# A change to a kernel

A Trainium2 kernel in Tile. Each change is traced through the code before it is run; then its result is given, and at the end why.

## The inputs

From the reference program:

~~~python
D_MODEL = 1024
BATCH = 1
SEQ = 512
DEPTH = 1
CHUNK = 64
GMLP_BLOCK = 128
GMLP_WIDTH = D_MODEL
GMLP_GROUPS = 8
GMLP_GROUP_DIM = GMLP_WIDTH // GMLP_GROUPS
MLSTM_HEADS = 4
MLSTM_HEAD_DIM = 256
MLSTM_WIDTH = MLSTM_HEADS * MLSTM_HEAD_DIM
CONV_K = 4
FFN_DIM = 4 * D_MODEL
EPS = 1e-6
OFF_U = 0
OFF_V = OFF_U + GMLP_WIDTH
OFF_Q = OFF_V + GMLP_WIDTH
OFF_K = OFF_Q + MLSTM_WIDTH
OFF_MV = OFF_K + MLSTM_WIDTH
OFF_O = OFF_MV + MLSTM_WIDTH
OFF_I = OFF_O + MLSTM_WIDTH
OFF_F = OFF_I + MLSTM_HEADS
OFF_GA = OFF_F + MLSTM_HEADS
OFF_GB = OFF_GA + D_MODEL
IN_COLS = OFF_GB + D_MODEL
_first_inputs = first_inputs
_narrow_inputs = first_inputs
DEPTH_2 = 2
HEAD_DIM = 64
A_HEADS = 4
DILATED_PATTERNS = ((128, 1), (512, 4), (2048, 16))
WIN_BLOCK = 64
B_HEADS = 8
MLA_Q_LORA = 384
MLA_KV_LORA = 256
MLA_NOPE = 64
MLA_ROPE = 32
MLA_V = 64
ROPE_THETA = 10000.0
C_HEADS = 4
DIFF_QK = 32
DIFF_V = 64
D_FF = 2816
QUERY_BLOCK = 128
NEG_INF = -1e30
def setup_inputs(seed=0):
    out = dict(first_inputs(seed))
    for name, value in second_inputs(seed + 1).items():
        if name != "x":
            out[name + "_2"] = value
    return out
def setup_inputs(seed=0):
    import zlib
    import numpy as np
    out = dict(_drawn_inputs(seed))
    spreads = {}
    factors = {'conv_b': 6.487,
     'ffn1_norm_2': 8.0,
     'mix_norm_2': 8.0,
     'mla_q_norm_2': 8.0,
     'mla_w_uq_2': 5.788,
     'mla_kv_norm_2': 8.0,
     'diff_lambda_q1_2': 8.0,
     'diff_lambda_k1_2': 8.0,
     'diff_lambda_q2_2': 8.0,
     'diff_lambda_k2_2': 8.0,
     'diff_head_norm_2': 41.789,
     'ffn2_norm_2': 8.0,
     'final_norm_2': 8.061}
    for name, (base, spread) in spreads.items():
        noise = np.random.default_rng([zlib.crc32(name.encode()), seed]).standard_normal(out[name].shape)
        drawn = base * np.exp(spread * noise) if base else spread * noise
        out[name] = __import__('jax').numpy.asarray(drawn.astype(out[name].dtype))
    for name, factor in factors.items():
        out[name] = (out[name] * factor).astype(out[name].dtype)
    return out
~~~

## The kernel

This version passes the check below. Parts that the changes do not touch are left out, as marked.

~~~python
import functools
import math
from contextlib import ExitStack
import numpy as np
import concourse.bass as bass
import concourse.tile as tile
from concourse import mybir
from concourse._compat import with_exitstack
F32 = mybir.dt.float32
F32R = mybir.dt.float32r
I32 = mybir.dt.int32
AF = mybir.ActivationFunctionType
# ... lines 13 to 15 left out
P = 128
T = 512
NT = 4
D = 1024
KT = 8
EPS = 1e-6
NEG = -1e30
SLOT = 1032
CYCLE = 1 / 2400.0
FF1 = 4096
FF2 = 2816
NF2 = FF2 // P
PAR = {}
_n = 0
for _name, _w in [
    ("norm1", 8), ("norm2", 8), ("final1", 8), ("ffn1n0", 8), ("ffn1n1", 8), ("mixn0", 8), ("mixn1", 8),
    ("ffn2n0", 8), ("ffn2n1", 8), ("final2", 8), ("bada", 48), ("convw", 64), ("convb", 16), ("hng", 8),
    ("qn0", 3), ("qn1", 3), ("kvn0", 2), ("kvn1", 2), ("dhn0", 1), ("dhn1", 1), ("gbi", 1), ("gbf", 1),
    ("lam0", 128), ("lam1", 128),
]:
    PAR[_name] = (_n, _n + _w)
    _n += _w
NPAR = _n
CST = {}
_n = 0
for _name, _w in [("ident", 128), ("mrot", 128), ("g", 896), ("bones", 2), ("inv", 1), ("ph", 1),
                  ("p2h", 1), ("p2l", 1)]:
    CST[_name] = (_n, _n + _w)
    _n += _w
NCST = _n
FM1 = []
for _h in range(4):
    FM1 += [("q", 2 * _h), ("q", 2 * _h + 1), ("k", 2 * _h), ("k", 2 * _h + 1)]
    if _h:
        FM1 += [("o", 2 * _h), ("o", 2 * _h + 1), ("gb", 2 * _h), ("gb", 2 * _h + 1)]
for _g in range(8):
    FM1 += [("u", _g), ("ga", _g)]
FM1_AT = {k: i for i, k in enumerate(FM1)}
FM2 = ["aq0", "aq1", "ak0", "ak1", "cq0", "cq1", "cq2", "ckv0", "ckv1", "kpe", "dq0", "dq1", "dk0", "dk1"]
FM2_AT = {k: i for i, k in enumerate(FM2)}
TWO_PI = 2.0 * math.pi
CW1 = 6.28125
CW2 = float(np.float32(np.frombuffer(np.uint32(
    np.frombuffer(np.float32(TWO_PI - CW1).tobytes(), np.uint32)[0] & 0xFFFFF000).tobytes(), np.float32)[0]))
CW3 = float(np.float32(TWO_PI - CW1 - CW2))
# ... lines 61 to 69 stand in the diff
HEAD = (1.5, 1.0, 2.3, 2.0, 0.6)
ADA0 = 31.0
GATE = (3.0, 3.0, 1.5, 2.0, 1.5)
NORM = (3.6, 0.4, 1.6, 1.5, 1.2)
INV = (2.5, 1.5)
CHAIN = (4.0, 4.0, 3.3, 4.5)
END = (2.0, 1.0)
EARLY = 4
XLP = (0, 1, 2, 3, 4)
POOL1 = ("q",)
POOL2 = (True, True, False, 3)
POOLK = (0, 2, 5)
DUP = ("avav", "avvv")
QUADRANTS = ((0, 1, 2), (1, 2, 0), (2, 0, 1), (3, 0, 1))
WBUFS = (4, 2, 5, 3)
SLOTS = 24
EXTRA = 7
CHUNKS = (5, 5, 4, 4, 4)
PLAIN = 5
PAIRS = ((0, 1), (2,), (3,), (), ())
H = T // 2
ORDERED = {"start": ("PE", "DVE", "Activation", "SP"), "rest": ("PE",), "gmlp": (), "heads": (), "mix": ("PE",),
           "ffn": ("PE",), "end": ("PE",)}
LAM_INIT = [0.8 - 0.6 * math.exp(-0.3 * l) for l in range(2)]
SLOPES = [2.0 ** (-(i + 1)) for i in range(8)]
class Chain:
    def __init__(self, net, gen):
        self.net, self.gen, self.at, self.done = net, gen, net.t, False
        net.chains.append(self)
        self.run()
    def run(self):
        while not self.done and self.at <= self.net.t:
            self.step()
    def step(self):
        try:
            self.at = self.net.t + next(self.gen)
        except StopIteration:
            self.done = True
            self.net.chains.remove(self)
    def finish(self):
        while not self.done:
            self.step()
def drain(gen):
    while True:
# ... lines 114 to 117 left out
class Net:
    def __init__(self, ctx, tc, a):
# ... lines 120 to 123 left out
        self.wp = pool("weights", 3)
        self.big = pool("big", SLOTS)
        self.tp = pool("tmp", 7)
        self.sp = pool("small", 4)
# ... lines 128 to 130 left out
        self.small = "t"
# ... lines 132 to 153 left out
    def slot(self, name, dt=F32R, extra=False):
        return (self.extra if extra else self.big).tile([P, SLOT], dt, name=name, tag="extra" if extra else "slot", bufs=EXTRA if extra else SLOTS)
# ... lines 156 to 163 left out
        return self.sp.tile([P, n], F32, name=name, tag=tag or f"tiny{n}", **({"bufs": bufs} if bufs else {}))
    def spend(self, us):
        self.t += us
        for c in list(self.chains):
            c.run()
    def in_order(self, phase):
        return self.tc.manual_schedule(engines={getattr(mybir.EngineType, e) for e in ORDERED[phase]}) if ORDERED[phase] else ExitStack()
    def bank(self, tag, name):
        tag = self.small if tag == "small" else tag
        return self.ps.tile([P, T], F32, name=name, tag=tag, bufs=self.psb[tag])
    def split(self, hi, lo, src, pool=False):
        self.nc.scalar.activation(hi, src, AF.Copy)
        (self.nc.gpsimd if pool else self.nc.vector).tensor_tensor(lo, src, hi.bitcast(F32), op=ALU.subtract)
    def split_scaled(self, hi, lo, src, col):
        self.nc.scalar.activation(hi, src, AF.Copy, scale=col)
        self.nc.vector.scalar_tensor_tensor(lo, src, col, hi.bitcast(F32), op0=ALU.mult, op1=ALU.subtract)
    def load_weights(self, src, f):
        raw = self.wp.tile([P, 1024], F32, name="wraw", tag="wraw", bufs=WBUFS[0])
        with self.tc.issue_after(self.last_load.ins) if self.last_load else ExitStack():
            self.last_load = self.nc.sync.dma_start(out=raw[:, :f], in_=src[:, :f])
# ... lines 184 to 192 left out
    def weights(self, src, nk, n, pool=False):
        return self.split_weights(self.load_weights(src, nk * n), nk, n, pool)
# ... lines 195 to 209 left out
    def act_slots(self, name, nk, extra=0):
        out = []
        for i in range(nk):
            s = self.slot(f"{name}{i}", extra=i < extra)[:, :1024].rearrange("p (s t) -> p s t", s=2)
            out.append((s[:, 0], s[:, 1]))
# ... lines 215 to 221 left out
    def split_mod(self, hi, lo, src, rb, scale, shift):
        nc = self.nc
        t = self.tmp("xr")
        nc.vector.scalar_tensor_tensor(t, src, scale, rb, op0=ALU.mult, op1=ALU.mult)
# ... lines 226 to 239 left out
    def tok_sum(self, acc, rows=P, what=None, n=1):
        ps = self.bank("small", "toksum")
        what = self.ones[:, 0:1] if what is None else what
# ... lines 243 to 245 left out
    def g_bcast(self, f8, name, out=None, tag="small", keep=False, tiles=range(NT)):
# ... lines 247 to 261 left out
        if out is None:
            out = self.sp.tile([P, T], F32, name=name, tag="rb", bufs=3)
        nc.scalar.activation(out, pb, AF.Copy)
        return out
    def g_bcast4(self, r, name, **k):
# ... lines 267 to 270 left out
        return (yield from self.g_bcast(f8, name, **k))
    def sq_acc(self, acc, src, first, scale=None):
        nc = self.nc
        if first:
            nc.scalar.activation(acc, src, AF.Square, **({"scale": scale} if scale is not None else {}))
            return
        t = self.tmp("sq")
        nc.scalar.activation(t, src, AF.Square, **({"scale": scale} if scale is not None else {}))
# ... lines 279 to 281 left out
    def start(self):
# ... lines 283 to 334 left out
        rb = drain(bc)
        for k in range(KT):
            (xh, xl), shift, t = xs[k], self.mod[:, k:k + 1], self.tmp("xr")
            wh, wl = self.split_weights(ww[k], 5, P, pool=True)
            nc.vector.scalar_tensor_tensor(t, x[:, k], sc1[k], rb, op0=ALU.mult, op1=ALU.mult)
# ... lines 340 to 379 left out
    def g_gates(self, ps):
# ... lines 381 to 430 left out
        for j in range(NT):
# ... lines 432 to 434 left out
            for i in range(j + 1, NT):
                tot = b[:, i * P - 1:i * P]
                o = self.tiny("off", 1, tag="off", bufs=4)[:4]
                if off is None:
# ... lines 439 to 455 left out
    def fm1(self, key):
        out = self.bank("g", f"{key[0]}{key[1]}")
        self.gemm_fm(out, self.weights(self.a["w1f"][FM1_AT[key]], KT, P, pool=key[0] in POOL1), self.xs)
        return out
    def tm_proj(self, src, tag, name, xs):
        banks = [self.bank(tag, name + "a"), self.bank(tag, name + "b")]
        outs = [banks[j // 2][:, (j % 2) * 256:(j % 2) * 256 + 256] for j in range(NT)]
        us = [self.weights(src[i], 4, 256) for i in range(2)]
# ... lines 464 to 472 left out
    def g_mlstm(self, h, qk, v, gates):
        nc = self.nc
        while not gates.done:
# ... lines 476 to 504 left out
        def weigh(J, w, sc):
# ... lines 506 to 510 left out
            pj.append((hi, lo))
# ... lines 512 to 522 left out
        for I in range(NT):
# ... lines 524 to 543 left out
        rs = yield from self.g_rsqrt(var, 1.0, NT)
        nc.vector.tensor_tensor(rs, rs, den, op=ALU.mult)
        yield HEAD[2]
        for I in range(NT):
# ... lines 548 to 557 left out
    def ogate(self, kk, o=None, gb=None):
        nc = self.nc
        nc.scalar.activation(self.yb[kk], self.fm1(("o", kk)) if o is None else o, AF.Sigmoid)
        t = self.tmp("sgb")
        nc.scalar.activation(t, self.fm1(("gb", kk)) if gb is None else gb, AF.Sigmoid)
# ... lines 563 to 572 left out
    def block1_in(self):
# ... lines 574 to 583 left out
        for h in range(4):
# ... lines 585 to 590 left out
            heads.append(Chain(self, self.g_mlstm(h, qk, self.mv(h), gates)))
# ... lines 592 to 606 left out
        norm = Chain(self, self.g_layernorm(v, lng, lnb))
        mg = self.act_slots("mg", KT)
        mixed = []
        def mixing(g, u):
            while not norm.done or (g and not mixed[g - 1].done):
# ... lines 612 to 625 left out
        for g in range(8):
# ... lines 627 to 631 left out
            mixed.append(Chain(self, mixing(g, u)))
# ... lines 633 to 637 left out
    def g_layernorm(self, v, gain, shift):
# ... lines 639 to 646 left out
        rs = yield from self.g_rsqrt(st[:, :, 1:2].rearrange("p j n -> p (j n)"), 1.0, NT)
# ... lines 648 to 655 left out
    def block1_rest(self, mg):
# ... lines 657 to 664 left out
        for n in range(KT):
            o = self.bank("g", "wo")
            self.gemm_fm(o, self.weights(a["w1o"][n], KT, P), mg)
# ... lines 668 to 670 left out
        norm = self.norm(acc)
        xs = self.act_slots("xm", KT)
        def modulated():
            while norm.rb is None:
                yield 0.5
            for k in range(KT):
                self.split_mod(xs[k][0], xs[k][1], x[:, k], norm.rb, s2[:, k:k + 1], mod[:, 24 + k:25 + k])
# ... lines 678 to 682 left out
        for half in range(2):
            hid = self.act_slots("hid", 16, EXTRA)
            def evacuate(i, o, shifted):
                t = self.tmp("relu")
                if shifted is None:
                    nc.scalar.activation(t, o, AF.Relu)
                else:
                    norm.finish()
                    c = self.tiny("ffc", 1, bufs=4)
                    nc.vector.tensor_reduce(c, shifted, axis=AX.X, op=ALU.add)
                    nc.vector.tensor_tensor(t, o, norm.rb, op=ALU.mult)
# ... lines 694 to 696 left out
            late = []
            for i in range(16):
                o, w, shifted = self.bank("g", "ff1"), self.weights(a["w1a"][16 * half + i], KT, P), None
                if half == 0 and i < EARLY:
                    self.gemm_fm(o, w, xp)
                    ps = self.bank("small", "ffc")
# ... lines 703 to 710 left out
                late.append((i, o, shifted))
                if shifted is None or len(late) > 1:
                    evacuate(*late.pop(0))
            while late:
                evacuate(*late.pop(0))
            if half:
                nx = self.act_slots("x2", KT)
            for n in range(KT):
                o = self.bank("g", "ff2")
                for i in range(2):
                    self.gemm_fm(o, self.weights(a["w1b"][half, n, i], KT, P), hid, 8 * i, i == 0, i == 1)
# ... lines 722 to 726 left out
        def gen():
# ... lines 728 to 730 left out
            r = yield from self.g_rsqrt(p0, 1.0 / D, NT)
# ... lines 732 to 734 left out
            rr = yield from self.g_rsqrt(r2, 1.0 / D, NT)
            nc.vector.tensor_tensor(rr, rr, r, op=ALU.mult)
            yield 0.4
            box.rb = yield from self.g_bcast4(rr, "rb2")
            box.rbx = yield from self.g_bcast4(r, "rbx")
            yield 70.0
            yield from self.g_tables()
        box = Chain(self, gen())
        box.rb = box.rbx = None
        box.gain = fgn
        return nx, box
    def residual(self, n, o, scale, nx, gain, acc):
        nc, x = self.nc, self.x
        if scale is None:
# ... lines 749 to 751 left out
        if nx is not None:
            self.split_scaled(nx[n][0], nx[n][1], x[:, n], self.par(gain, n))
        self.sq_acc(acc, x[:, n], n == 0)
    def norm(self, acc, keep=None):
        def gen():
# ... lines 757 to 760 left out
            box.r = yield from self.g_rsqrt(ps, 1.0 / D, NT, tag=keep)
            box.rb = yield from self.g_bcast4(box.r, "rb")
        box = Chain(self, gen())
        box.r = box.rb = None
# ... lines 765 to 792 left out
    def g_block_weights(self, raw):
# ... lines 794 to 798 left out
        def part(names, src):
# ... lines 800 to 802 left out
            self.split(hi, lo, src)
# ... lines 804 to 855 left out
    def ffn(self, xs, norm, which, gain):
# ... lines 857 to 860 left out
        gains = norm.gain if which == 0 else self.par(("ffn1n0", "ffn2n0", "ffn1n1", "ffn2n1")[which], 0, KT)
        half = self.halves("xhalf", 4)
        def operands(k):
            t = [self.tmp("xr"), self.tmp("xr")]
            for i, kk in enumerate((k, k + 4)):
                nc.vector.scalar_tensor_tensor(t[i], x[:, kk], gains[:, kk:kk + 1], norm.rb, op0=ALU.mult, op1=ALU.mult)
            acts.append(self.sums_of(*t, next(half), False))
# ... lines 868 to 871 left out
        class Plain:
# ... lines 873 to 876 left out
            def prepare(me, raw):
                out = []
                for r in raw:
                    out.append(self.split_weights(r, KT, P))
                    yield
                return out
            def run(me, w, between):
                og, ou = self.bank("g", "gate"), self.bank("g", "up")
                for n, (o, u) in enumerate(((og, w[1]), (ou, w[0]))):
                    for k, _ in enumerate(self.g_gemm(o, u, xs)):
                        if k % 3 == 2:
                            between()
                while norm.rb is None:
                    norm.step()
                t, u = self.tmp("t"), self.tmp("u")
                nc.vector.tensor_tensor(t, og, norm.rb, op=ALU.mult)
                nc.scalar.activation(t, t, AF.Silu)
                nc.vector.tensor_tensor(u, ou, norm.rb, op=ALU.mult)
                nc.vector.tensor_tensor(t, t, u, op=ALU.mult)
                keep(me.i, t)
                for k in PAIRS[me.i]:
                    operands(k)
        class Up:
# ... lines 900 to 904 left out
            def run(me, w, between):
                t, u = self.tmp("t"), self.tmp("u")
                def on(what, o):
                    if what == "e1":
                        nc.scalar.activation(t[:, :H], o, AF.Copy)
                    elif what == "g1":
                        nc.scalar.activation(u[:, H:], o, AF.Copy)
                    elif what == "e2":
                        nc.scalar.activation(u[:, :H], o, AF.Copy)
                    elif what == "f":
                        nc.vector.tensor_tensor(t[:, :H], o, t[:, :H], op=ALU.add)
                        nc.scalar.activation(t[:, :H], t[:, :H], AF.Silu)
                    elif what == "g2":
                        nc.vector.tensor_tensor(u[:, :H], o, u[:, :H], op=ALU.add)
                    elif what == "e3":
                        nc.vector.tensor_tensor(u[:, H:], o, u[:, H:], op=ALU.add)
                    else:
                        nc.scalar.activation(t[:, H:], o, AF.Silu)
                        nc.vector.tensor_tensor(t, t, u, op=ALU.mult)
                        keep(me.i, t)
                self.block(w, acts, on, between)
                if which == 0 and me.i == PLAIN:
                    while norm.rbx is None:
                        norm.step()
                    for k in range(KT):
                        nc.vector.scalar_tensor_tensor(x[:, k], x[:, k], self.par("final1", k), norm.rbx, op0=ALU.mult, op1=ALU.mult)
        nx = [None] * KT
        acc = self.acc("acc")
        class Down:
# ... lines 934 to 941 left out
            def run(me, w, between):
                o, n = self.bank("g", "down"), me.n
                act = [hid[me.k0 + k] for k in range(me.nk)]
                for k, _ in enumerate(self.g_gemm(o, w, act)):
                    if k == 1:
                        self.close_block()
                    between()
                nc.vector.scalar_tensor_tensor(x[:, n], o, 0.5, x[:, n], op0=ALU.mult, op1=ALU.add)
                if me.c < len(CHUNKS) - 1:
                    return
                if gain:
                    if n == 0:
                        nx[:] = self.act_slots("xs", KT)
                    self.split_scaled(nx[n][0], nx[n][1], x[:, n], self.par(gain, n))
                self.sq_acc(acc, x[:, n], n == 0)
                if not gain:
                    nc.scalar.activation(x[:, n], x[:, n], AF.Copy, scale=self.par("final2", n))
        class End(Down):
            def load(me):
                return [Down.load(Down(me.c, n)) for n in (KT - 2, KT - 1)]
            def prepare(me, raw):
                out = []
                for r in raw:
                    out.append(self.split_weights(r, me.nk, P))
                    yield
                return out
            def run(me, w, between):
                ends = []
                for half in range(2):
                    cols = slice(H * half, H * half + H)
                    act = [(xh[:, cols], xl[:, cols]) for xh, xl in (hid[me.k0 + k] for k in range(me.nk))]
                    outs = [self.bank("g", "down")[:, :H] for _ in range(2)]
                    for o, u in zip(outs, w):
                        self.gemm_fm(o, u, act)
                    ends.append(Chain(self, self.g_end(half, cols, outs, acc)))
                for end in ends:
                    end.finish()
# ... lines 979 to 981 left out
        for c, nk in enumerate(CHUNKS):
            downs = [Down(c - 1, n) for n in range(KT)] if c else []
            for j in range(nk):
                items.append(ups.pop(0))
# ... lines 986 to 991 left out
        for n, item in enumerate(items):
            if n + 3 < len(items):
                raws.append(items[n + 3].load())
            ahead, done = (items[n + 1].prepare(raws[n + 1]) if n + 1 < len(items) else iter(())), []
            def between():
                if not done:
                    try:
                        next(ahead)
                    except StopIteration as e:
                        done.append(e.value)
            item.run(w, between)
            while not done:
                between()
            w = done[0]
        self.close_block()
        if gain:
            norm = self.norm(acc, keep="rkeep")
        order.close()
        return (nx, norm) if gain else None
    def g_end(self, half, cols, outs, acc):
# ... lines 1012 to 1022 left out
        ps = self.bank("small", "toksum")
        tiles = (2 * half, 2 * half + 1)
# ... lines 1025 to 1028 left out
        r = yield from self.g_rsqrt(ps[:, tiles[0]:tiles[1] + 1], 1.0 / D, 2)
# ... lines 1030 to 1032 left out
        pb = yield from self.g_bcast(f8, "rb", keep=True, tiles=tiles)
        rb = self.tmp("rb")[:, :256]
        nc.scalar.activation(rb, pb[:, cols], AF.Copy)
        for engine, first, n in ((nc.vector, 0, 3), (nc.gpsimd, 5, 3), (nc.vector, 3, 2)):
            tiles = slice(first, first + n)
            for t in range(first, first + n):
                y = self.x[:, t, cols]
                engine.tensor_tensor(y, y, pb[:, cols] if engine is nc.vector else rb, op=ALU.mult)
            nc.sync.dma_start(out=self.a["out"].rearrange("n p t -> p n t")[:, tiles, cols], in_=self.x[:, tiles, cols])
    def g_tables(self):
        nc, a = self.nc, self.a
        pi = self.tmp("posi", I32)
        pj = self.sp.tile([P, 4], I32, name="posj", tag="posj", bufs=1)
        with self.tc.issue_after(self.last_load.ins):
            nc.sync.dma_start(out=self.cst[:, P:], in_=a["cst"][:, P:])
            nc.sync.dma_start(out=pi, in_=a["posr"])
            nc.sync.dma_start(out=pj, in_=a["posc"])
        self.posr = self.cp.tile([P, T], F32, name="posr")
        self.posc = self.cp.tile([P, 32], F32, name="posc")
        yield 5.0
        after = nc.vector.tensor_copy(self.posr, pi)
        for h in range(8):
            nc.vector.tensor_scalar(self.posc[:, 4 * h:4 * h + 4], pj, -SLOPES[h], None, op0=ALU.mult)
        ang, k = self.tmp("ang"), self.tmp("kk")
        nc.vector.tensor_scalar(ang, self.posr, self.c("inv"), None, op0=ALU.mult)
        nc.vector.tensor_scalar(k, ang, 1.0 / TWO_PI, self.c("ph"), op0=ALU.mult, op1=ALU.add)
        nc.vector.tensor_scalar(k, k, MAGIC, None, op0=ALU.add)
        nc.vector.tensor_scalar(k, k, -MAGIC, None, op0=ALU.add)
        yield 3.0
        for cw in (CW1, CW2, CW3):
            nc.vector.scalar_tensor_tensor(ang, k, -cw, ang, op0=ALU.mult, op1=ALU.add)
        yield 3.0
        nc.vector.tensor_scalar(ang, ang, self.c("p2h"), self.c("p2l"), op0=ALU.add, op1=ALU.add)
        nc.vector.tensor_scalar(ang, ang, math.pi, -math.pi, op0=ALU.min, op1=ALU.max)
        self.rot = self.cp.tile([P, T], F32, name="rot")
        nc.scalar.activation(self.rot, ang, AF.Sin)
        yield 3.0
        with self.tc.issue_after(after.ins):
            self.lams = [self.lam(l) for l in range(2)]
    def lam(self, l):
        nc = self.nc
        pl = self.par(f"lam{l}", 0, 128).rearrange("p (a b n) -> p a b n", a=2, b=2)
        t = self.tiny("lamt", 64, tag="lamt", bufs=1).rearrange("p (a n) -> p a n", a=2)
        nc.vector.tensor_tensor(t, pl[:, :, 0], pl[:, :, 1], op=ALU.mult)
        s = self.tiny("lams", 2)
        nc.vector.tensor_reduce(s, t, axis=AX.X, op=ALU.add)
        nc.scalar.activation(s, s, AF.Exp)
        out = self.tiny("lam", 1, tag=f"lam{l}", bufs=1)
        nc.vector.tensor_tensor(out, s[:, 1:2], s[:, 0:1], op=ALU.subtract)
        nc.vector.tensor_scalar(out, out, -LAM_INIT[l], None, op0=ALU.add)
        return out
    def pt_slot(self):
# ... lines 1085 to 1094 stand in the diff
            return getattr(chain, name)
        def feature(key, done):
# ... lines 1097 to 1104 stand in the diff
                nc.vector.scalar_tensor_tensor(t, o, factor, get(norm, "rb"), op0=ALU.mult, op1=ALU.mult)
                yield
                qk = self.act_slots(key, 1)[0]
                self.split(*qk, t, POOL2[2])
                S[key] = qk
                yield
            return feature(key, done)
        def split_values(out, o, scale, n):
            out, o = out.rearrange("p (h s c) -> p h s c", h=n, s=2), o.rearrange("p (h c) -> p h c", h=n)
            self.split_scaled(out[:, :, 0], out[:, :, 1], o, scale)
        def stacked(key, factor, query):
            def done(o):
                t = self.tmp("qf")
                nc.vector.scalar_tensor_tensor(t, o, factor, get(norm, "rb"), op0=ALU.mult, op1=ALU.mult)
                st = self.wide(key, 4)
                for i in range(4):
                    home, second, third = QUADRANTS[i]
                    rows = [slice(32 * n, 32 * n + 32) for n in (home, *((second, third) if query else (third, second)), 2)]
                    nc.scalar.activation(st[i][rows[0]], t[rows[0]], AF.Copy)
                    nc.vector.tensor_tensor(st[i][rows[1]], t[rows[0]], st[i][rows[0]].bitcast(F32), op=ALU.subtract)
                    if DUP[query][i] == "a":
                        nc.scalar.activation(st[i][rows[2]], t[rows[0]], AF.Copy)
                    else:
                        nc.vector.tensor_copy(st[i][rows[2]], t[rows[0]])
                    if i == 3:
                        nc.vector.tensor_copy(st[i][rows[3]], st[i][rows[1]])
                    yield
                S[key] = st
            return feature(key, done)
        def values(name, src):
            def run(us):
                banks = [self.bank("g", name + "a"), self.bank("g", name + "b")]
                outs = [banks[j // 2][:, (j % 2) * 256:(j % 2) * 256 + 256] for j in range(NT)]
                for j in range(NT):
                    for k in range(KT):
                        wh, wl = us[k // 4]
                        xh, xl = xs[k]
                        s = slice(j * P, (j + 1) * P)
                        self.mm3(outs[j], xh[:, s], xl[:, s], wh[:, k % 4], wl[:, k % 4], k == 0, k == KT - 1)
                        self.spend(3 * 256 * CYCLE)
                        if k % 2:
                            yield
                r = get(norm, "r")
                v = self.wide(name, NT)
                for j in range(NT):
# ... lines 1150 to 1156 stand in the diff
                    S[name], S[name, "acc"] = [], self.acc("accq")
                t = self.act_slots(f"{name}{i}", 1)[0]
                S[name].append(t)
                self.sq_acc(S[name, "acc"], o, i == 0)
                yield
                self.split_scaled(*t, o, self.par(gn, i))
                if i == n - 1:
                    S[name, "norm"] = box = Chain(self, last())
                    box.s = box.b = None
                yield
            return feature(f"{name}{i}", done)
        def latent_norm(name, dim):
            yield CHAIN[0]
            box = S[name, "norm"]
            ps = self.tok_sum(S[name, "acc"])
            self.t += 0.6
            yield 0.4
            r = get(norm, "r")
            ss = self.tiny("ssq", 4)
            nc.vector.tensor_tensor(ss, ps, r, op=ALU.mult)
            nc.vector.tensor_tensor(ss, ss, r, op=ALU.mult)
            s = yield from self.g_rsqrt(ss, 1.0 / dim, NT, tag="s" + name)
            nc.vector.tensor_tensor(s, s, r, op=ALU.mult)
            box.s = s
            yield CHAIN[2] - 1.0
            b = yield from self.g_bcast4(s, "b" + name)
            if name == "ckv":
                box.b = b
                return
            cs = self.wide("cs", 2, F32)
            for i in range(2):
                yield 1.0
                nope, rope = slice(64 * i, 64 * i + 64), slice(64 - 64 * i, 128 - 64 * i)
                nc.vector.tensor_scalar(cs[i][nope], b[nope], csc, None, op0=ALU.mult)
                nc.vector.scalar_tensor_tensor(cs[i][rope], b[rope], csc, self.rot[rope], op0=ALU.mult, op1=ALU.mult)
            box.b = cs
        def rotated_key():
            def done(o):
                t = self.tmp("kpt")
                nc.vector.tensor_tensor(t, o, get(norm, "rb"), op=ALU.mult)
                nc.vector.tensor_tensor(t, t, self.rot, op=ALU.mult)
                S["kk"] = [self.act_slots(f"kk{i}", 2) for i in range(2)]
                S["rotation"] = Chain(self, rotation(t))
                yield
# ... lines 1201 to 1212 left out
            def load():
                w = self.kilo("wpe", 2)[:, :1024].rearrange("p (k n) -> p k n", k=KT)
                raw = self.load_weights(a["w2f"][l, FM2_AT["kpe"]], KT * P)
# ... lines 1216 to 1219 left out
            def run(w):
                o = self.bank("g", "kpe")
                for k in range(KT):
                    for i in range(2):
                        nc.tensor.matmul(o, w[:, k], xs[k][i], start=k + i == 0, stop=k + i == KT)
                    self.spend(2 * T * CYCLE)
                    yield
                yield from done(o)
            return load, run
        def latent_values():
            def run(w):
                vb = [self.slot(f"vb{j}")[:, :1024] for j in range(NT)]
                ckv = S["ckv"]
                for j in range(NT):
                    o = self.bank("g", "vb")
                    for k in range(2):
                        s = slice(j * P, (j + 1) * P)
                        self.mm3(o, ckv[k][0][:, s], ckv[k][1][:, s], w[0][:, k], w[1][:, k], k == 0, k == 1)
                        self.spend(3 * T * CYCLE)
                        yield
                    split_values(vb[j], o, get(S["ckv", "norm"], "s")[:, j:j + 1], 8)
                S["vb"] = vb
            return lambda: self.weights(a["w2kv"][l], 2, T, pool=True), run
        def latent_qk(pr):
            def run(w):
                wh, wl = w
                wk = [t[:, 0, :256].rearrange("p (k n) -> p k n", k=2) for t in w]
                wq = [t[:, 0, 256:].rearrange("p (k n) -> p k n", k=3) for t in w]
                while pr > 1 and scored[0] < 2 * pr - 2:
                    yield "wait"
                S["rotation"].finish()
                kk = S["kk"][pr % 2]
                ok = self.bank("g", "kb")
                yield from self.g_gemm(ok, wk, S["ckv"])
                kf = self.tmp("kbf")
                nc.vector.tensor_tensor(kf, ok, get(S["ckv", "norm"], "b"), op=ALU.mult)
                for hh in range(2):
                    yield
                    nope = slice(64 * hh, 64 * hh + 64)
                    self.split(kk[hh][0][nope], kk[hh][1][nope], kf[nope], POOL2[0])
                qq = self.act_slots("qq", 2)
                for hh in range(2):
                    oq = self.bank("g", "qb")
                    yield from self.g_gemm(oq, wq, S["cq"], cols=slice(hh * P, (hh + 1) * P))
                    qf = self.tmp("qbf")
                    nc.vector.tensor_tensor(qf, oq, get(S["cq", "norm"], "b")[hh], op=ALU.mult)
                    yield
                    self.split(qq[hh][0], qq[hh][1], qf, POOL2[1])
                S["qq", pr] = qq
                yield
            return lambda: self.weights(a["w2qk"][l, pr], 1, 1024, pool=True), run
        job = {"vd": values("vd", a["w2t"][l, 1]), "va": values("va", a["w2t"][l, 0]), "kr": rotated_key(), "vb": latent_values()}
        for i in range(2):
            job[f"dq{i}"], job[f"dk{i}"] = stacked(f"dq{i}", -(32.0 ** -0.5), True), stacked(f"dk{i}", 1.0, False)
            job[f"aq{i}"], job[f"ak{i}"] = scaled(f"aq{i}", -0.125), scaled(f"ak{i}")
            job[f"ckv{i}"] = latent("ckv", i, 2, f"kvn{l}", lambda: latent_norm("ckv", 256))
        for i in range(3):
            job[f"cq{i}"] = latent("cq", i, 3, f"qn{l}", lambda: latent_norm("cq", 384))
        for i in range(4):
            job[f"qk{i}"] = latent_qk(i)
        jobs = [job[k] for k in JOBS.split()]
        nx = []
        acc = self.acc("acc")
        def output():
            load = lambda n: self.weights(a["w2o"][l, n], KT, P, pool=n < POOL2[3])
            banks, ws = [], [load(0)]
            for n in range(3):
                banks.append(self.bank("g", "wo2"))
                for k in range(KT - 1):
                    while not ready[MIX_ORDER[k]]:
                        yield "wait"
                    wh, wl = ws[n]
                    xh, xl = mixed[MIX_ORDER[k]]
                    self.mm3(banks[n], wh[:, k], wl[:, k], xh, xl, k == 0, False)
                    self.spend(3 * T * CYCLE)
                    yield
                    if k == 0 and n < 2:
                        ws.append(load(n + 1))
            while not ready[MIX_ORDER[KT - 1]]:
                yield "wait"
            nx.extend(self.act_slots("xs", KT))
            k = KT - 1
            for n in range(3):
                wh, wl = ws[n]
                xh, xl = mixed[MIX_ORDER[k]]
                self.mm3(banks[n], wh[:, k], wl[:, k], xh, xl, False, True)
                self.spend(3 * T * CYCLE)
                self.residual(n, banks[n], None, nx, gain, acc)
            for n in range(3, KT):
                o = self.bank("g", "wo2")
                self.gemm_fm(o, load(n), [mixed[i] for i in MIX_ORDER])
                self.residual(n, o, None, nx, gain, acc)
        def filler():
# ... lines 1313 to 1319 stand in the diff
        owed = [0.0]
        def pieces(us):
            owed[0] = min(owed[0] + us, 5.0)
            while owed[0] > 0:
                start = self.t
                if next(fill, "wait") == "wait":
                    break
                owed[0] -= max(self.t - start, STEP)
        def need(*keys):
            for k in keys:
                while k not in S:
                    next(fill)
        def slope_dist(h, j):
            bias = self.tmp("bias")
            nc.scalar.activation(bias, self.posr, AF.Abs, bias=self.posc[:, 4 * h + j:4 * h + j + 1], scale=SLOPES[h])
            return bias
        def softmax(p, src, mn, sm, scale):
            nc.scalar.activation(p, src, AF.Exp, bias=mn, scale=scale, accum_out=sm)
        def scores(q, k):
            sc = self.bank("s", "sc")
            self.mm3(sc, *q, *k, True, True)
            self.spend(3 * T * CYCLE)
            return sc
        def rest(st, j, p, values, h):
            tr = self.bank("t", "ptr")
            for b in range(NT):
                nc.tensor.transpose(tr[:, b * P:(b + 1) * P], p[:, b * P:(b + 1) * P], self.c("ident"))
            self.spend(0.45)
            yield
            if j % 2 == 0:
                st["pt"] = self.pt_slot()
            ph, pl = st["pt"]
            s = slice((j % 2) * P, (j % 2 + 1) * P)
            pt, t4 = st["pt"], tr.rearrange("p (b q) -> p b q", b=NT)
            nc.scalar.activation(ph[:, :, s], t4, AF.Copy)
            yield
            nc.vector.tensor_tensor(pl[:, :, s], t4, ph[:, :, s].bitcast(F32), op=ALU.subtract)
            yield
            if j % 2:
                if j == 1:
                    st["out"] = self.bank("v", "pv")
                o = st["out"][:, (j // 2) * 256:(j // 2) * 256 + 256]
                for b in range(NT):
                    for i in range(2):
# ... lines 1364 to 1366 left out
        def diff_tile(st, h, j):
            pr, hh = h // 2, h % 2
            need("vd", f"dq{pr}", f"dk{pr}")
# ... lines 1370 to 1376 left out
            for c in range(2):
# ... lines 1378 to 1384 left out
                ps.append(p)
# ... lines 1386 to 1391 left out
            yield from rest(st, j, ps[0], S["vd"], h)
# ... lines 1393 to 1399 left out
        def diff_norm(pr, od, s0):
# ... lines 1401 to 1411 left out
            y = yield from self.g_rsqrt(v8, 1.0 / 64.0, 8)
            nc.vector.scalar_tensor_tensor(y, y, 1.0 - LAM_INIT[l], f8, op0=ALU.mult, op1=ALU.mult)
            yield CHAIN[2]
            fb = yield from self.g_bcast(y, "fb")
# ... lines 1416 to 1425 left out
        def inverse(pr):
# ... lines 1427 to 1430 left out
            S["inverse", pr] = yield from self.g_bcast(f8, "fb", tag="t")
# ... lines 1432 to 1444 left out
                ready[i] = True
        def dil_tile(st, h, j):
            pr, hh = h // 2, h % 2
            need("va", f"aq{pr}", f"ak{pr}")
            bias = slope_dist(2 * h, j)
            nc.gpsimd.tensor_tensor(bias, bias, self.c("g")[:, (3 - j) * P:(3 - j) * P + T], op=ALU.add)
            yield
            rows = slice(64 * hh, 64 * hh + 64)
            sc = scores([t[rows, j * P:(j + 1) * P] for t in S[f"aq{pr}"]], [t[rows] for t in S[f"ak{pr}"]])
            p, mn = self.tmp("p"), self.tiny("mn", 1, bufs=4)
            nc.vector.tensor_tensor_reduce(p, sc, bias, 1.0, 3.0e38, op0=ALU.add, op1=ALU.min, accum_out=mn)
            softmax(p, p, mn, sums(pr, hh, j), -1.0)
            if hh and j == NT - 1:
                S["scale", pr] = Chain(self, inverse(pr))
            yield
            yield
            yield from rest(st, j, p, S["va"], h)
            if j == NT - 1:
                keep(st, pr, hh)
            yield
        def latent_tile(st, h, j):
            pr, hh = h // 2, h % 2
            need("vb", ("qq", pr))
            yield
            sc = scores([t[:, j * P:(j + 1) * P] for t in S["qq", pr][hh]], S["kk"][pr % 2][hh])
            p, mn = self.tmp("p"), self.tiny("mn", 1, bufs=4)
            nc.vector.tensor_reduce(mn, sc, axis=AX.X, op=ALU.max, negate=True)
            softmax(p, sc, mn, sums(2 + pr, hh, j), 1.0)
            if j == NT - 1:
                scored[0] = h + 1
            if hh and j == NT - 1:
                S["scale", 2 + pr] = Chain(self, inverse(2 + pr))
            yield
            yield
            yield from rest(st, j, p, S["vb"], h)
            if j == NT - 1:
                keep(st, 2 + pr, hh)
            yield
        kinds = {"d": diff_tile, "a": dil_tile, "m": latent_tile}
        tiles = []
        for name in HEADS.split():
            st = {}
            tiles += [(name[0], kinds[name[0]](st, int(name[1]), j)) for j in range(NT)]
# ... lines 1488 to 1493 stand in the diff
                    next(tiles[t - lag][1])
            pieces(PIECE[tiles[min(max(t, 0), n - 1)][0]])
        for _ in fill:
            pass
        self.small = "t"
        return nx, self.norm(acc)
    def run(self):
        nc, a = self.nc, self.a
        self.space("slots")
        mg = self.block1_in()
        with self.in_order("rest"):
            xs, norm = self.block1_rest(mg)
        for l in range(2):
            self.space(f"blocks{2 * l}")
            xs, norm = self.ffn(xs, norm, 2 * l, f"mixn{l}")
            self.space(f"slots{l}")
            with self.in_order("mix"):
                xs, norm = self.mix(l, xs, norm, f"ffn2n{l}")
            if l == 0:
                self.space("blocks1")
                xs, norm = self.ffn(xs, norm, 1, "ffn1n1")
        self.space("blocks3")
        self.ffn(xs, norm, 3, None)
@with_exitstack
def body(ctx: ExitStack, tc: tile.TileContext, aps):
    Net(ctx, tc, aps).run()
def _units(w):
    K, N = w.shape
    return w.reshape(K // P, P, N // P, P).transpose(2, 1, 0, 3).reshape(N // P, P, K)
def _fm(v):
    return np.asarray(v).reshape(-1, P).T
def _tm(w, n):
    w = w[:, n * 256:(n + 1) * 256].reshape(2, 4, P, 256)
    return w.transpose(0, 2, 1, 3).reshape(2, P, 1024)
def consts():
    cst = np.zeros((P, NCST), np.float32)
    def put(name, v):
        v = np.asarray(v, np.float32)
        s = CST[name][0]
        cst[:v.shape[0], s:s + v.shape[1]] = v
    put("ident", np.eye(P))
    i = np.arange(P)
    put("mrot", i[:, None] % 32 == i[None, :] % 32)
# ... lines 1537 to 1560 left out
def layout(I):
# ... lines 1562 to 1615 left out
    for l in range(2):
        for f in ("ffn1", "ffn2"):
            gate.append(np.stack([_units(g(f"{f}_w_up_2")[l]), _units(g(f"{f}_w_gate_2")[l])], axis=1))
            down.append(_units(g(f"{f}_w_down_2")[l]))
# ... lines 1620 to 1622 left out
    for l in range(2):
# ... lines 1624 to 1627 left out
        fm.append(_units(np.concatenate([w[:, 0:512], w[:, 768:768 + 640], pe, sw, pe, sw, w[:, C:C + 512]], axis=1)))
        tm.append(np.stack([_tm(w[:, 512:768], 0), _tm(w[:, C + 512:C + 768], 0)]))
# ... lines 1630 to 1633 left out
        q.append(uq.reshape(3, P, 4, 256).transpose(2, 1, 0, 3).reshape(4, P, 768))
# ... lines 1635 to 1638 left out
        kv.append(vv)
    A["w2f"], A["w2t"], A["w2qk"] = np.stack(fm), np.stack(tm), np.stack(q)
    A["w2kv"] = np.stack(kv)
    wo = []
    for l in range(2):
        w = g("w_out_2")[l].reshape(KT, P, D)[MIX_ORDER].reshape(D, D)
        wo.append(_units(w))
    A["w2o"] = np.stack(wo)
    return {k: np.ascontiguousarray(v) for k, v in A.items()}
def kernel(**inputs):
    import concourse.bacc as _bacc
    from concourse.bass_utils import run_bass_kernel_spmd as _run
# ... lines 1651 to 1659 left out
~~~

## The check

Each version is built for the chip and then run in the instruction-level simulator with its race detector on. The run must end, and the outputs must be finite and agree with the reference within bounds. A version can fail by a data race, a semaphore race, a deadlock, NaN or inf, wrong values, a read of memory that it has not written, or a refusal by the build. The simulator fills memory that was never written with NaN and refuses most reads of bytes that still belong to an earlier tile. Tile gives a tile its slot at its first write; tiles of one tag take their slots in the order in which the code first writes them, while other ready work may be reordered; a deadlock over slots is found when the kernel is built. The race detector takes semaphore waits and drains, with what follows from them, as order. Queue order serves between TensorE's matmuls and transposes, except in the row-tile case below; on another engine it does not order a compute instruction's write after an earlier compute instruction's read, whatever the distance. It also counts as data races, when nothing orders them, two engines on one PSUM bank and 32-partition quadrant, reads included; two matmuls from different row tiles of one tiling mode into one bank and quadrant; and two Pool instructions in which different Q7 cores both read or both write the same 16 partitions, the cores being counted from each operand's start partition. A wait on an engine's compute instruction covers its earlier compute instructions. Most reads of SBUF or PSUM bytes last written under another tensor's name are refused, padding included.

## Change 1, to the kernel above

~~~diff
--- before.py
+++ after.py
@@ -61,9 +61,10 @@
 MAGIC = 12582912.0
 HEADS = "d0 d1 a0 a1 d2 d3 a2 a3 m0 m1 m2 m3 m4 m5 m6 m7"
 MIX_ORDER = [6, 7, 0, 1, 2, 3, 4, 5]
-JOBS = "vd dq0 dk0 dq1 aq0 va ak0 dk1 aq1 cq0 cq1 ak1 cq2 ckv0 ckv1 kr vb qk0 qk1 qk2 qk3"
-FIRST = "vd dq0 dk0 dq1 aq0"
-PIECE = {"d": 2.2, "a": 2.7, "m": 0.6}
+JOBS = "dq0 vd dk0 aq0 va ak0 dq1 dk1 ckv0 ckv1 aq1 cq0 cq1 cq2 ak1 kr vb qk0 qk1 qk2 qk3"
+FIRST = "dq0 vd dk0"
+EASY = ("dq0", "vd", "dk0", "aq0")
+PIECE = {"d": 2.6, "a": 3.3, "m": 0.6}
 STEP = 0.4
 LAG = 2
 HEAD0 = 6.5
@@ -1085,10 +1086,10 @@
         return [self.slot(n)[:, :1024].rearrange("p (b q) -> p b q", b=NT) for n in ("pth", "ptl")]
     def mix(self, l, xs, norm, gain):
         nc, a = self.nc, self.a
-        self.small = "g"
+        self.small = "t"
         csc = 96.0 ** -0.5
         mixed, ready = [None] * KT, [False] * KT
-        S, scored = {}, [0]
+        S, scored, late = {}, [0], []
         def get(chain, name):
             while getattr(chain, name) is None:
                 chain.step()
@@ -1097,8 +1098,11 @@
             def run(w):
                 o = self.bank("g", key)
                 yield from self.g_gemm(o, w, xs)
-                yield from done(o)
-            return lambda: self.weights(a["w2f"][l, FM2_AT[key]], KT, P, pool=True), run
+                if norm.rb is None:
+                    late.append(done(o))
+                else:
+                    yield from done(o)
+            return lambda: self.weights(a["w2f"][l, FM2_AT[key]], KT, P, pool=key not in EASY), run
         def scaled(key, factor=1.0):
             def done(o):
                 t = self.tmp("qf")
@@ -1150,7 +1154,7 @@
                     split_values(v[j], outs[j], r[:, j:j + 1], 4)
                     yield
                 S[name] = v
-            return lambda: [self.weights(src[i], 4, 256, True) for i in range(2)], run
+            return lambda: [self.weights(src[i], 4, 256, name not in EASY) for i in range(2)], run
         def latent(name, i, n, gn, last):
             def done(o):
                 if i == 0:
@@ -1313,7 +1317,10 @@
             w = jobs[0][0]()
             for i, (_, run) in enumerate(jobs):
                 ahead = jobs[i + 1][0]() if i + 1 < len(jobs) else None
-                yield from run(w)
+                for piece in run(w):
+                    yield piece
+                    while late and norm.rb is not None:
+                        yield from late.pop(0)
                 w = ahead
             yield from output()
         fill = filler()
@@ -1488,6 +1495,7 @@
         n = len(tiles)
         with self.in_order("ffn"):
             need(*FIRST.split())
+        self.small = "g"
         for t in range(-1, n + 3 + LAG + 1):
             for lag in (1 + LAG, 1, 0, 1 + LAG, 3 + LAG, LAG, 2 + LAG, -1):
                 if 0 <= t - lag < n:
~~~

### Trace

1. Hunks in order.
 - Constants: `JOBS` is reordered, `FIRST` shrinks to `dq0 vd dk0`, `EASY` is new, and `PIECE` grows for d and a.
 - `self.small` is "t" from the start of `mix`, which moves the PSUM tag of `tok_sum` and `g_bcast`. `late` is a new list.
 - `feature.run` may put `done(o)` into `late`, so a "g" bank is held longer.
 - `pool=key not in EASY` and `name not in EASY` move the weight splits of four jobs from Pool to VectorE.
 - `filler` drains `late` after each piece.
 - `self.small = "g"` is set after `need(*FIRST.split())`.

2. Names. `late` is bound in `S, scored, late = {}, [0], []`, before `feature` and `filler` are called. `EASY` is at module level. `key` is the argument of `feature(key, done)`, and `name` that of `values(name, src)`. `norm` is an argument of `mix`. `done(o)` on a generator function only makes a generator; nothing is traced until it is advanced.

3. First job by hand, dq0. `o = self.bank("g", key)`, then eight k steps of three 512-column matmuls: 3·512/2400 = 0.64 µs each, 5.1 µs in all.
 If `norm.rb` is still None, `late` becomes [done(o)] and run ends without a yield. The `for piece` loop ends with `late` full, and vd starts. Is dq0's result lost? No. The drain sits inside every later job's loop, and vd yields on `if k % 2`, four times per j, so 16 times over its matmuls. Each piece tests `late and norm.rb is not None`.
 If rb never appeared during vd, dk0 would append too and aq0 would follow. `need` keeps calling `next(fill)` until "dq0", "vd" and "dk0" are all in S, so no tile uses a missing key.

4. Can the held bank deadlock? dq0's bank is released once the `scalar_tensor_tensor` that makes t has read it, and that needs norm.rb. rb comes from a broadcast matmul on PE, whose order is fixed by `in_order`. A cycle needs PE to reach a "g" tile with no free slot before that matmul is traced.
 - Live "g" tiles: dq0 one, vd two (`banks = [...a, ...b]`), then dk0 one. `psb` is in left-out lines. `output` holds three at once (`banks.append(self.bank("g", "wo2"))` for n = 0..2), while no other job is running, so at least three are plausible. With three, dq0 and vd fit. dk0 would be the fourth.
 - Is rb traced before dk0's first matmul? vd spends 32·0.32 = 10.2 µs after dq0's 5.1, so 15.4 µs of `spend` pass, and each `spend` runs the norm chain. The visible `NORM` delays sum to 8.3 µs, though which of them this chain uses is not printed. vd's `get(norm, "r")` also forces r to be traced before any vd evacuation. On these numbers rb exists midway through vd, and dq0's `done` drains there.

5. Does draining inside vd break anything? The drain traces one scalar_tensor_tensor and the `st` copies between vd matmuls, on ACT and DVE. vd's own banks and the tile v are separate. `late.pop(0)` happens before its yields, so no entry runs twice. "wait" pieces pass through `yield piece` unchanged, so `pieces` still sees them and breaks.

6. `self.small`: which banks do the norm's tiles take? During FIRST the norm's `toksum` and its broadcast go to "t". The other "t" users are `rest` (`self.bank("t", "ptr")`) and `inverse` (`tag="t"`), both traced only after `need(*FIRST)`. So "t" is otherwise idle, and a norm matmul cannot queue behind the held "g" bank. That removes the very cycle of step 4 in which the broadcast itself needs a "g" slot. Afterwards small is "g", as before the change. The tag exists in this space, since `rest` uses it.

7. Job order. Do all consumers follow producers?
 - qk0 reads `S["ckv"]`, `S["cq"]`, `S["rotation"]`. kr, ckv and cq all precede it. vb reads `S["ckv"]` and the s of its norm through `get`.
 - `latent.done` for ckv sets `S["ckv"], S["ckv","acc"]` at i = 0, and creates its chain at i = 1. Order ckv0, ckv1 holds, as does cq0, cq1, cq2.
 - Both families call `self.acc("accq")`. If it has one buffer, cq0's `sq_acc` waits for the ckv `tok_sum`. That is traced `CHAIN[0]` = 4.0 µs after ckv1. aq1 now lies between and spends 5.1 µs, and cq0's own gemm adds as much before its done. So the reader is traced first, and PE order cannot invert it.
 - `latent_norm` reads `S[name, "norm"]` only after its first yield, and the Chain constructor stops there because at > t.

8. Tag "rb", three slots. The residents are norm.rb, last read in kr; bckv, now made earlier and read until qk3; and bcq, freed after the two `cs` steps. `diff_norm`'s fb also lands there, and `inverse`'s does too.
 Trial timing: aq0, va, ak0 take 20.5 µs against about eight d pieces of 2.6. dq1, dk1, ckv0, ckv1, aq1 take 25.6 µs against eight a pieces of 3.3 (26.4). So bckv appears near the end of a1, and cq0, cq1, cq2, ak1 fall in d2 and d3.
 Then norm.rb and bckv hold two slots, and bcq shares the third with fb tiles. A cycle would need an fb whose release waits on PE work behind bcq's consumers. The inverse of pair 0 is consumed by `keep` a few steps after a1's last tile, well before bcq. bcq's own consumers are DVE operations on `csc` and `self.rot`, needing no PE. No cycle appears.

9. Tag "slot", 24. Does the reorder raise the peak? By kr every projection is alive in either order: xs 8, cq 3, ckv 2, aq1, ak1 and the rest. Old pacing reached kr around a2, and the new pacing reaches it around a2 as well, since shorter FIRST is offset by larger `PIECE`. `wide` and `kilo` are not printed, so no total can be formed.

10. Weight splits on VectorE. `(self.nc.gpsimd if pool else self.nc.vector).tensor_tensor` in `split` shows the pattern; `split_weights` is left out. Other calls such as the "o" projection already pass pool False, and the operands are SBUF. All start at partition 0 for full tiles, so the hang the Trainium skill's VectorE page describes for inputs in different quadrants is not opened. Arithmetic is the same subtraction.

11. Does the deferral change values? `done` reads the same o and the same norm.rb. The bank is a live tile until that read, so Tile keeps it from reuse. The final job cannot leave `late` full: rb exists by then, since `get(norm, "rb")` in kr forces it.

12. Weighing. No certain fault was found. The riskiest new access is dq0's late PSUM read. It is closed by the drain `while late and norm.rb is not None` together with "t" carrying the norm's banks. What remains is a slot deadlock through the unseen `psb`, `wide` and "rb" rotation under the new job order. The forecast is that the version passes.

Verdict before the run: it passes the check (chance of passing: 77 in 100).

### Result

The version deadlocked.

~~~text
DeadlockException: Deadlock detected!
Tile wsp_12724 (needed by I-12725, InstActivation from kernel.py::176) is waiting for a slot of tag 'w2k' of pool 'weights' (bufs=3); all of that tag's slots are held by wsp_11892, wsp_12007, wsp_12694.
Tile wraw_13121 (needed by I-13122, InstDMACopy from kernel.py::184) is waiting for a slot of tag 'wraw' (without tag= or offset=, a tile's tag is its name) of pool 'weights' (bufs=4); all of that tag's slots are held by wraw_12722, wraw_12923, wraw_13049, wraw_13085.
Tile ptl_12068 (needed by I-12078, InstTensorTensor from kernel.py::1363) is waiting for a slot of tag 'slot' of pool 'big' (bufs=24); all of that tag's slots are held by ckv00_10969, ckv10_11074, cq00_11355, cq10_11484, cq20_11554, cs0_11714, kk00_11670, kk01_11671, kk10_11672, kk11_11673, mix0_11381, pth_12010, pth_12067, ptl_12011, qq0_11810, qq0_11937, qq1_11811, qq1_11938, va0_10576, va1_10577, vb0_11679, vb1_11680, vb2_11681, vb3_11682.
Tile bc_t_12094 (needed by I-12095, InstMatmult from kernel.py::250) is waiting for a slot of tag 't' of pool 'psum' (bufs=2); all of that tag's slots are held by ptr_12053, ptr_12079.
If the tiles on a line above must be live at the same time, raise bufs= for their tag or give some of them another tag.
  line 1663, in kernel: with tile.TileContext(nc, schedule_with_timeline_sim=True) as tc:
~~~

## Trying a fix

All 24 "slot" tiles are held; `ptl_12068` would be the 25th. Held: ckv 2, cq 3, cs 1, kk 4, vb 4, qq of two pairs 4, va 2, mix0 1, and three pt tiles. `ptl_12068` waits for the pair 12010/12011, whose remaining PV matmuls follow `bc_t_12094` in fixed PE order. That broadcast, likely `inverse(1)`, waits for `ptr_12053`, which the blocked subtraction must read. The w2k and wraw lines look like followers. In the new `JOBS` ak1 stands behind all cq and ckv jobs, so a2's `need` forces them early; with `PIECE` 3.3, qk1 then makes its qq before a3 ends. A repair can keep that qq pair from overlapping va. Gating qk1 keeps order and pacing; 24 slots stay.

~~~diff
--- before.py
+++ after.py
@@ -1250,5 +1250,5 @@
                 wk = [t[:, 0, :256].rearrange("p (k n) -> p k n", k=2) for t in w]
                 wq = [t[:, 0, 256:].rearrange("p (k n) -> p k n", k=3) for t in w]
-                while pr > 1 and scored[0] < 2 * pr - 2:
+                while (pr == 1 and "va read" not in S) or scored[0] < 2 * pr - 2:
                     yield "wait"
                 S["rotation"].finish()
@@ -1469,4 +1469,6 @@
             if j == NT - 1:
                 keep(st, pr, hh)
+                if h == 3:
+                    S["va read"] = True
             yield
         def latent_tile(st, h, j):
~~~

Without the second qq pair, the tiles of that message come to 25 - 2 = 23 of 24. The flag is set five tile steps after a3's last score, at t = 36, when every reader of va is traced; m2's `need` for qk1 comes at t = 39, so it cannot spin forever. Afterwards qq takes what va gave back. Remaining risk: likely mix allocations in left-out `keep` lines, and a later "g", "t" or "rb" cycle that this one hid, since qk1 now bunches into m0 and m1. Chance of passing: 77 in 100.

The patched version deadlocked.

~~~text
DeadlockException: Deadlock detected!
Tile wsp_12715 (needed by I-12716, InstActivation from kernel.py::176) is waiting for a slot of tag 'w2k' of pool 'weights' (bufs=3); all of that tag's slots are held by wsp_11794, wsp_11892, wsp_12233.
Tile wraw_13085 (needed by I-13086, InstDMACopy from kernel.py::184) is waiting for a slot of tag 'wraw' (without tag= or offset=, a tile's tag is its name) of pool 'weights' (bufs=4); all of that tag's slots are held by wraw_12713, wraw_12759, wraw_12923, wraw_13049.
Tile pair_11998 (needed by I-11999, InstActivation from kernel.py::1441) is waiting for a slot of tag 'od' of pool 'small' (bufs=1); all of that tag's slots are held by od_11649.
Tile pv_12025 (needed by I-12026, InstMatmult from kernel.py::1371) is waiting for a slot of tag 'v' of pool 'psum' (bufs=1); all of that tag's slots are held by pv_11912.
[cut]
~~~

### A second try, on top of the first

The first slot shortage no longer shows, but the patch fell short; the message is cut. `pv_12025` waits for `pv_11912`, which `pair_11998` must evacuate, and that tile waits for `od_11649`, the only od buffer. By the numbering it is likely the d2/d3 output, which `diff_norm` must read, and the pair is likely a2's. `diff_norm` needs a broadcast matmul. Chains advance only by `spend`; the gate answers "wait" at once, so `pieces` breaks and the clock loses the 3.3 that an a tile's filler used to add. That broadcast then likely falls behind `pv_12025` in fixed PE order. While the gate waits it has to charge the filler's time, as qk1 did in the first failing version, where no od line stood. This keeps the qq pair late and the chains on their old clock.

~~~diff
--- before.py
+++ after.py
@@ -1251,4 +1251,6 @@
                 wq = [t[:, 0, 256:].rearrange("p (k n) -> p k n", k=3) for t in w]
                 while (pr == 1 and "va read" not in S) or scored[0] < 2 * pr - 2:
+                    if pr == 1:
+                        self.spend(PIECE["a"])
                     yield "wait"
                 S["rotation"].finish()
~~~

Each call of `pieces` during the wait now adds 3.3 to the clock, so `diff_norm` should trace its broadcast before a3's PV bank, as it did before the gate. That slot count stays 23 of 24. Risks: the cut lines may name another cause, the left-out lines of `keep` may allocate more, and `inverse` broadcasts now come earlier among the two "t" banks. The wait ends at t = 36, before m2's `need`. Chance of passing: 66 in 100.

The patched version passed the check.

The patch cures the fault for the check; the patched version was not run on a chip. The charged wait follows a guess at left-out lines (`diff_norm`, `keep`). The last two versions differ only in that hunk, so the runs show that the missing clock mattered, but not that the broadcast of `diff_norm` was the matmul that came late. "Chains advance only by `spend`" was too strict: `get` and `finish` also step a chain. Nor does the wait keep the old clock throughout: once the m0 tiles begin, it still charges 3.3 per call where their piece is 0.6. "`need` forces them early" is unproven: through t = 22 the filler's nominal 68.0 µs already exceeds the 66.6 through ak1. "23 of 24" also rests on unseen allocations. qk1's overlap with late a tiles is given up; `PIECE["a"]` is another place to mend.

## Why change 1 failed

The rule is Tile's slot allocation, shown in the message: a tile that finds all slots of its tag held waits for a release, and in fixed PE order that release must not stand behind the waiting work. Before the change FIRST held five jobs and pacing alone protected these lines: nominally 80.6 µs of filler against 75.1 through `qk1`, narrowed further by STEP charges. The change made that 97.0 against 85.3, and `pr > 1` guarded neither of the first two pairs.

The second deadlock rests on another rule: a chain that no `get`, `finish` or direct `step` call moves advances only by `spend`, so a filler that waits without spending delays the chain's matmuls in traced PE order, possibly behind the work that needs them. The run with the charged wait bears this out.

On a chip. The build stops while the instructions are being ordered, so no program exists and nothing reaches a chip.

The trace in hindsight. Step 9 went wrong: "the new pacing reaches it around a2 as well" was taken as closing the pool, and the peak was judged at `kr`, before `vb` and `qq` exist. Its "By kr every projection is alive" was false too: around a2, heads a0 and a1 have already used aq0 and ak0. Step 8's own timeline put the later peak inside the a heads. With cq0 to ak1 (20.5 µs) filling d2 and d3, the remaining `kr`, `vb`, `qk0` and `qk1` cost about 18.8 µs, below the 26.4 µs of eight a pieces at 3.3. So two qq pairs could be live beside `va` and the `pth`/`ptl` pairs, and `pr > 1` would not stop them. `PIECE`, `JOBS` and `latent_qk` show that much. The earlier kernel's 21.6 µs (eight a pieces of 2.7) nominally allows it too, and that kernel passed, so the count shows a larger risk and not the deadlock itself.

Step 6 named both "t" users, `rest` and `inverse`, but examined them only during FIRST. Step 8 looked for cycles in "rb" and found none, without joining "t", "slot" and the PE order, as `rest` allows.

To carry over. When a change raises a filler's budget or reorders its jobs, sum the budget against the job costs up to each unguarded job, then list which tiles of the shared tag are live together at that point. Then look for a cycle through the PSUM tag and the fixed PE order. When a guard makes the filler wait, check also what clock the chains still get.
